# A change to a kernel

A Trainium2 kernel in Tile. Each change is traced through the code before it is run; then its result is given, and at the end why.

## The inputs

From the reference program:

~~~python
D_MODEL = 1024
BATCH = 1
SEQ = 512
DEPTH = 1
CHUNK = 64
D_MIX = D_MODEL
D_RNN = D_MIX // 2
RNN_BLOCKS = 8
RNN_BLOCK = D_RNN // RNN_BLOCKS
CONV_WIDTH = 4
RG_C = 8.0
N_HEADS = 8
HEAD_DIM = 64
D_ATTN = N_HEADS * HEAD_DIM
IDX_HEADS = 8
IDX_DIM = 64
TOPK_KEYS_MAX = 256
Q_BLOCK = 128
N_EXPERTS = 32
TOPK_EXPERTS = 4
D_FF = D_MODEL
SWIGLU_ALPHA = 1.702
SWIGLU_LIMIT = 7.0
MOE_BLOCK = 256
EPS = 1e-6
IN_SPLITS = [D_RNN, D_RNN, D_ATTN, D_ATTN, D_ATTN, IDX_HEADS * IDX_DIM, IDX_DIM, IDX_HEADS]
D_IN = sum(IN_SPLITS)
kernel_name = "hybrid_rglru_dsa_moe_adaln"
_drawn_inputs = setup_inputs
def setup_inputs(seed: int = 0) -> dict:
    key = jax.random.key(seed)
    ks = jax.random.split(key, 26)
    f32 = jnp.float32
    L = DEPTH
    def nrm(k, shape, scale):
        return jax.random.normal(k, shape, f32) * scale
    a_c = jax.random.uniform(ks[12], (L, D_RNN), f32, 0.81, 0.998)
    sig = a_c ** (1.0 / RG_C)
    return {
        "x": nrm(ks[0], (BATCH, SEQ, D_MODEL), 1.0),
        "c": nrm(ks[1], (BATCH, D_MODEL), 1.0),
        "w_ada": nrm(ks[2], (L, D_MODEL, 6 * D_MODEL), 0.5 * D_MODEL ** -0.5),
        "b_ada": nrm(ks[3], (L, 6 * D_MODEL), 0.02),
        "norm1_g": 1.0 + nrm(ks[4], (L, D_MODEL), 0.02),
        "w_in": nrm(ks[5], (L, D_MODEL, D_IN), D_MODEL ** -0.5),
        "conv_w": nrm(ks[6], (L, CONV_WIDTH, D_RNN), CONV_WIDTH ** -0.5),
        "conv_b": nrm(ks[7], (L, D_RNN), 0.02),
        "w_rg_a": nrm(ks[8], (L, RNN_BLOCKS, RNN_BLOCK, RNN_BLOCK), RNN_BLOCK ** -0.5),
        "b_rg_a": nrm(ks[9], (L, D_RNN), 0.02),
        "w_rg_x": nrm(ks[10], (L, RNN_BLOCKS, RNN_BLOCK, RNN_BLOCK), RNN_BLOCK ** -0.5),
        "b_rg_x": nrm(ks[11], (L, D_RNN), 0.02),
        "lru_lambda": jnp.log(sig) - jnp.log1p(-sig),
        "q_norm_g": 1.0 + nrm(ks[13], (L, HEAD_DIM), 0.02),
        "k_norm_g": 1.0 + nrm(ks[14], (L, HEAD_DIM), 0.02),
        "kidx_norm_g": 1.0 + nrm(ks[15], (L, IDX_DIM), 0.02),
        "rg_out_g": 1.0 + nrm(ks[16], (L, D_RNN), 0.02),
        "attn_out_g": 1.0 + nrm(ks[17], (L, D_ATTN), 0.02),
        "w_out": nrm(ks[18], (L, D_MIX, D_MODEL), D_MIX ** -0.5),
        "norm2_g": 1.0 + nrm(ks[19], (L, D_MODEL), 0.02),
        "w_router": nrm(ks[20], (L, D_MODEL, N_EXPERTS), D_MODEL ** -0.5),
        "b_router": nrm(ks[21], (L, N_EXPERTS), 0.01),
        "w1": nrm(ks[22], (L, N_EXPERTS, D_MODEL, 2 * D_FF), D_MODEL ** -0.5),
        "b1": nrm(ks[23], (L, N_EXPERTS, 2 * D_FF), 0.02),
        "w2": nrm(ks[24], (L, N_EXPERTS, D_FF, D_MODEL), D_FF ** -0.5),
        "b2": nrm(ks[25], (L, N_EXPERTS, D_MODEL), 0.02),
    }
def setup_inputs(seed=0):
    import zlib
    import numpy as np
    out = dict(_drawn_inputs(seed))
    spreads = {}
    factors = {'norm1_g': 3.487,
     'conv_b': 3.69,
     'b_rg_a': 8.0,
     'b_rg_x': 8.0,
     'q_norm_g': 8.0,
     'k_norm_g': 8.0,
     'kidx_norm_g': 4.812,
     'rg_out_g': 8.0,
     'attn_out_g': 8.0,
     'norm2_g': 3.954,
     'b_router': 7.618,
     'b1': 8.0,
     'b2': 43.744}
    for name, (base, spread) in spreads.items():
        noise = np.random.default_rng([zlib.crc32(name.encode()), seed]).standard_normal(out[name].shape)
        drawn = base * np.exp(spread * noise) if base else spread * noise
        out[name] = __import__('jax').numpy.asarray(drawn.astype(out[name].dtype))
    for name, factor in factors.items():
        out[name] = (out[name] * factor).astype(out[name].dtype)
    return out
~~~

## The kernel

This version passes the check below. Parts that the changes do not touch are left out, as marked.

~~~python
from contextlib import ExitStack
from functools import partial
import concourse.bass as bass
import concourse.tile as tile
from concourse import mybir
from concourse._compat import with_exitstack
F32 = mybir.dt.float32
F32R = mybir.dt.float32r
BF = mybir.dt.bfloat16
I32 = mybir.dt.int32
AF = mybir.ActivationFunctionType
OP = mybir.AluOpType
AX = mybir.AxisListType
PSUM = bass.MemoryType.PSUM
DRAM = bass.MemoryType.DRAM
S, D, H, HD, E, FF = 512, 1024, 8, 64, 32, 1024
NT = S // 128
KD = D // 128
EPS = 1e-6
NEG = -1.0e30
GONE = -3.0e38
LIMIT = 7.0
GLU_MAX = 6.9999532
CAP = 128
ARENA = 191
SLOT = 16
MAGIC = float(0x5F1FFFF9)
def at(ap, off, dims):
    return bass.AP(tensor=ap.tensor, offset=ap.offset + off, ap=dims)
@with_exitstack
def layer(ctx, tc, x, c, w_ada, b_ada, norm1_g, w_in, conv_w, conv_b, w_rg_a, b_rg_a, w_rg_x, b_rg_x,
# ... lines 32 to 34 left out
    V, A, T, G = nc.vector, nc.scalar, nc.tensor, nc.gpsimd
    dbg = dbg or {}
    def dump(name, t):
        if name in dbg:
            nc.gpsimd.dma_start(dbg[name], t)
    const = ctx.enter_context(tc.tile_pool(name="const", bufs=1))
    dram = ctx.enter_context(tc.tile_pool(name="dram", bufs=1, space=DRAM))
    psp = ctx.enter_context(tc.tile_pool(name="psp", bufs=1, space=PSUM))
    base = (nc.sbuf_usable_end - ARENA * 1024) // 1024 * 1024
    views = {}
    h2_d = dram.tile([S, D], F32, name="h2_d")
    mod_d = dram.tile([4, D], F32, name="mod_d")
    out_rows = out[0]
    bk = [psp.tile([128, 512], F32, name=f"bank{i}") for i in range(8)]
    turn = {}
    def bank(*which):
        n = turn[which] = turn.get(which, -1) + 1
        return bk[which[n % len(which)]]
    def mem(kb, *shape, dt=F32):
        n = 1
        for d in shape:
            n *= d
        key = (kb, n, dt)
        if key not in views:
            assert kb * 1024 % 32 == 0 and kb * 1024 + n * (2 if dt == BF else 4) <= nc.sbuf_usable_end - base
            views[key] = nc.alloc_sbuf_tensor_at(f"mem{len(views)}", [128, n], dt, offset=base + int(kb * 1024)).ap()
        v = views[key]
        if len(shape) > 1:
            names = "abcd"[:len(shape)]
            v = v.rearrange(f"p ({' '.join(names)}) -> p {' '.join(names)}", **dict(zip(names, shape)))
        return v
    def pair(kb, blocks, n, per, src):
        step = per * n / 256
        raw = [mem(kb + step * j, per, n) for j in range(blocks // per)]
        for j, t in enumerate(raw):
            src(t, slice(j * per, j * per + per))
        return raw, [mem(kb + step * j, per, n, dt=F32R) for j in range(blocks // per)]
    R = [SLOT * i for i in range(7)]
# ... lines 73 to 93 left out
    part = mem(R[6], NT, D)
# ... lines 95 to 98 left out
    G.iota(jp, pattern=[[1, 128]], base=0, channel_multiplier=-1)
    ident = const.tile([128, 128], F32)
    V.tensor_scalar(ident, jp, 0.0, None, op0=OP.is_equal)
    later = const.tile([128, 128], BF)
    V.tensor_scalar(later, jp, 0.0, None, op0=OP.is_gt)
    onesb = const.tile([128, 128], BF)
    V.memset(onesb, 1.0)
    ones = const.tile([128, 32], F32)
    V.memset(ones, 1.0)
    slots = const.tile([128, 128], BF)
    G.iota(slots, pattern=[[1, 128]], base=0, channel_multiplier=0, allow_small_or_imprecise_dtypes=True)
    tok = const.tile([128, NT], F32)
    G.iota(tok, pattern=[[128, NT]], base=0, channel_multiplier=1, allow_small_or_imprecise_dtypes=True)
    fold = const.tile([128, E], F32)
# ... lines 113 to 115 left out
    g2r = const.tile([128, D], F32)
    def rstd_of(ss, n, name, t=None):
        if t is None:
            t = const.tile([128, 3, ss.shape[-1]], F32, name=name, tag=name, bufs=2)
# ... lines 120 to 122 left out
        V.tensor_scalar(yi, v.bitcast(I32), 1, None, op0=OP.logical_shift_right)
# ... lines 124 to 128 left out
        return y
    def hilo(hi, lo, src, sub=None):
        A.copy(hi, src)
        (sub or V).tensor_sub(lo, src, hi)
    def mm3(p, ah, al, bh, bl, k, n):
        T.matmul(p, ah, bh, start=(k == 0), stop=False)
        T.matmul(p, al, bh, start=False, stop=False)
        T.matmul(p, ah, bl, start=False, stop=(k == n - 1))
    for i in range(NT):
        nc.sync.dma_start(xn[:, i], x[0, i * 128:(i + 1) * 128, :])
    cc = const.tile([128, KD], F32)
    nc.scalar.dma_start(cc, at(c, 0, [[KD, 128], [1, KD]]))
    bcols = const.tile([128, 3, KD], F32)
# ... lines 142 to 147 left out
    def load_ada(v, k, n):
        t = ada[2 * (1 - v) + k // 4]
        nc.sync.dma_start(t[:, k % 4:k % 4 + n], wa_v[:, k:k + n, v * D:(v + 1) * D])
# ... lines 151 to 155 left out
    for src, n in ((conv_w, 16), (conv_b, 4), (b_rg_a, 4), (b_rg_x, 4), (lru_lambda, 4), (rg_out_g, 4), (attn_out_g, 4)):
        nc.gpsimd.dma_start(sv[r0:r0 + n, :], at(src, 0, [[128, n], [1, 128]]))
        r0 += n
    for src in (q_norm_g, k_norm_g, kidx_norm_g):
        nc.gpsimd.dma_start(sv[r0:r0 + 1, :], at(src, 0, [[0, 1], [0, 2], [1, 64]]))
        r0 += 1
    def load_vki(t, ks):
        nc.sync.dma_start(t[:, :, 0:256], wi_v[:, ks, 2304:2560])
        nc.sync.dma_start(t[:, :, 256:328], wi_v[:, ks, 3072:3144])
    def load_in(kb, c0, n=512):
        return pair(kb, KD, n, 2, lambda t, ks: nc.sync.dma_start(t, wi_v[:, ks, c0:c0 + n]))
    def part_of(t, a, b):
        return [v[:, :, a:b] for v in t[0]], [v[:, :, a:b] for v in t[1]]
    ss = const.tile([128, NT], F32)
# ... lines 170 to 179 left out
    xT = [mem(112 + 2 * k, S) for k in range(4)] + [mem(131.375 + 2 * k, S) for k in range(4)]
# ... lines 181 to 185 left out
    cs = const.tile([128, KD], F32)
    A.activation(cs, cc, AF.Tanh, scale=0.5)
    V.scalar_tensor_tensor(cs, cs, 1.0, cc, op0=OP.add, op1=OP.mult)
# ... lines 189 to 200 left out
    A1 = const.tile([128, KD], F32)
    B1 = const.tile([128, KD], F32)
# ... lines 203 to 211 left out
    svt = const.tile([128, 43], F32)
# ... lines 213 to 223 left out
    coef = const.tile([128, 4], F32)
    A.activation(coef, svt[:, 28:32], AF.Exp, scale=-1.0)
    A.activation(coef, coef, AF.Ln, bias=1.0)
    V.tensor_scalar(coef, coef, -4.0, None, op0=OP.mult)
    npiece = [0]
    def split_in(raw, low, sub=None):
        npiece[0] += 1
        hi = mem(whi_at[(npiece[0] + 1) % 2], KD, raw[0].shape[2], dt=F32R)
        for q in range(4):
            hilo(hi[:, 2 * q:2 * q + 2], low[q], raw[q], sub)
        return hi, lambda k: low[k // 2][:, k % 2]
    def tok_piece(t, evac, sub=None):
        n = t[0][0].shape[2]
        hi, lo = split_in(*t, sub)
        for i in range(NT):
            p = bank(0, 1)
            sl = slice(i * 128, (i + 1) * 128)
            for k in range(KD):
                mm3(p[:, :n], hh[:, k, sl], hl[:, k, sl], hi[:, k, :], lo(k), k, KD)
            evac(i, p)
    def ch_piece(t, evac, b0, sub=None):
        hi, lo = split_in(*t, sub)
        for b in range(2):
            p = bank(0, 1)
            sl = slice(b * 128, (b + 1) * 128)
            for k in range(KD):
                mm3(p, hi[:, k, sl], lo(k)[:, sl], hh[:, k, :], hl[:, k, :], k, KD)
            evac(b0 + b, p)
    def halves(piece, t, evac, sub=None):
        for a in range(2):
            piece(part_of(t, 256 * a, 256 * a + 256), *evac(a), sub)
    def ev_vki(i, p):
        A.copy(zv[:, i, 256:512], p[:, 0:256])
        A.copy(kiwi[:, i, :], p[:, 256:328])
    def ev_tok(z, c0):
        return lambda i, p: A.copy(z[:, i, c0:c0 + 256], p[:, :256])
    def ev_qi(b, p):
        a, o = 2 * b, 2 * b + 1
        A.copy(qiT[0:64, a, :], p[0:64])
        V.tensor_sub(qiT[64:128, a, :], p[0:64], qiT[0:64, a, :])
        A.copy(qiT[64:128, o, :], p[64:128])
        V.tensor_sub(qiT[0:64, o, :], p[64:128], qiT[64:128, o, :])
    def ev_xr(b, p):
        A.copy(xrp[:, b, 3:], p)
    def ev_xg(b, p):
        A.copy(gx[:, b, :], p)
    hi, lo = split_in(*w_vki)
    ps = [bk[j] for j in (0, 1, 4, 5)]
    for third in range(2):
# ... lines 273 to 283 left out
    ssk = const.tile([128, NT], F32)
# ... lines 285 to 292 left out
    A.activation(kih, p, AF.Copy, scale=gki)
    V.scalar_tensor_tensor(kil, p, gki, kih, op0=OP.mult, op1=OP.subtract)
    wis = const.tile([128, NT, H], F32)
# ... lines 296 to 313 left out
    m8s = [[const.tile([128, 8], F32, name=f"m8{i}{j}") for j in range(2)] for i in range(1, NT)]
    def select(i, r):
        sc, m8 = mask[i], m8s[i - 1][r % 2]
        V.max(m8, sc)
        V.match_replace(sc, m8, sc, GONE)
        if r == 15:
            V.tensor_scalar(sc, sc, 0.5 * GONE, NEG, op0=OP.is_gt, op1=OP.mult)
# ... lines 321 to 323 left out
    def load_bd():
        G.memset(bd, 0.0)
        for g, w in enumerate((w_rg_a, w_rg_x)):
            for s in range(2):
                nc.sync.dma_start(bd[s * 64:(s + 1) * 64, g, :, s * 64:(s + 1) * 64],
                                    w[0, s::2].rearrange("b i j -> i b j"))
# ... lines 330 to 338 left out
        A.activation(m, pr, AF.Tanh, scale=0.5, bias=bra(b))
        A.activation(pi, pi, AF.Tanh, scale=0.5, bias=brx(b))
        V.scalar_tensor_tensor(u, pi, 1.0, u, op0=OP.add, op1=OP.mult)
        A.activation(a, m, AF.Exp, scale=coef[:, b:b + 1], bias=coef[:, b:b + 1])
        A.activation(m, m, AF.Tanh, scale=coef[:, b:b + 1], bias=coef[:, b:b + 1])
        A.activation(pr, a, AF.Square)
        V.scalar_tensor_tensor(m, pr, 1.0, m, op0=OP.add, op1=OP.mult)
    def rg_out():
        A.activation(rg_m, rg_m, AF.Sqrt, scale=-0.25)
        A.activation(gx, gx, AF.Gelu_apprx_tanh)
        for b in range(4):
            G.tensor_mul(rg_u[:, b], rg_u[:, b], rg_m[:, b])
            V.tensor_tensor_scan(yR[:, b], xrp[:, b, 3:], rg_u[:, b], 0.0, OP.mult, OP.add)
            G.tensor_mul(yR[:, b], gx[:, b], yR[:, b])
# ... lines 353 to 379 left out
    w_xg = load_in(R[2], 512)
    halves(ch_piece, w_xr, lambda a: (ev_xr, 2 * a), G)
    w_k = load_in(R[0], 1536)
    modulate(1)
    for b in range(4):
        rg_in(b)
    halves(ch_piece, w_xg, lambda a: (ev_xg, 2 * a), G)
    rg_out()
    brt = const.tile([128, E], F32)
    nc.scalar.dma_start(brt, at(b_router, 0, [[0, 128], [1, E]]))
    nc.scalar.dma_start(wrt, w_router[0].rearrange("(p k) e -> p k e", k=KD))
    b1h = const.tile([128, FF], F32R)
    b1f = mem(174.75, FF)
    for q in range(2):
        for s in range(2):
            nc.scalar.dma_start(b1f[64 * q + 32 * s:64 * q + 32 * s + 32], b1[0, :, q * FF:(q + 1) * FF])
    b1o = b1f.rearrange("p (f two) -> p f two", two=2)[:, :, 1]
    V.tensor_scalar(b1o, b1o, 1.0, None, op0=OP.add)
    A.copy(b1h, b1f)
    for q in range(2):
        s = slice(64 * q + 32, 64 * q + 64)
        V.tensor_sub(b1h[s], b1f[s], b1h[s])
# ... lines 402 to 405 left out
    def norm_heads(z, name, kb, tmp):
        sa = const.tile([128, NT * H], F32, name="sa" + name)
        for i in range(NT):
            sq = tmp[i % 2].rearrange("p (h d) -> p h d", h=H)
            A.activation(sq, z[:, i].rearrange("p (h d) -> p h d", h=H), AF.Square)
            V.reduce_sum(sa[:, i * H:(i + 1) * H], sq, axis=AX.X)
        return rstd_of(sa, HD, name, mem(kb, 3, NT * H)).rearrange("p (i h) -> p i h", i=NT)
    def prep_k(pr, r):
# ... lines 414 to 425 left out
    def prep_q(pr):
        p = bank(4, 5)
        for i in range(NT):
            T.transpose(p[:, i * 128:(i + 1) * 128], zq[:, i, pr * 128:(pr + 1) * 128], ident)
        for s in range(2):
            a, b = slice(64 * s, 64 * s + 64), slice(64 - 64 * s, 128 - 64 * s)
            h = 2 * pr + s
            A.activation(qT[a, h, :], p[a], AF.Copy, scale=gq[a])
            V.scalar_tensor_tensor(qT[b, h, :], p[a], gq[a], qT[a, h, :], op0=OP.mult, op1=OP.subtract)
    def rows_of(t, v):
        nc.sync.dma_start(t, at(mod_d, v * D, [[0, 128], [1, D]]))
    def split_out(a, kb, g):
        raw, low = wo[a]
        hi = mem(kb, 4, D, dt=F32R)
        for b in range(4):
            G.tensor_mul(raw[b][:, 0], raw[b][:, 0], g1r)
            A.activation(hi[:, b], raw[b][:, 0], AF.Copy, scale=g(b))
            V.scalar_tensor_tensor(low[b][:, 0], raw[b][:, 0], g(b), hi[:, b], op0=OP.mult, op1=OP.subtract)
        return hi, [v[:, 0] for v in low]
    ssA = const.tile([128, NT], F32)
# ... lines 446 to 462 left out
    def rg_out_tile(i, r, wh, wl):
        for n in range(2):
            p = bank(0, 1)
            ns = slice(n * 512, (n + 1) * 512)
            for b in range(4):
                sl = slice(i * 128, (i + 1) * 128)
                mm3(p, mh[:, b, sl], ml[:, b, sl], wh[:, b, ns], wl[b][:, ns], b, 4)
            V.scalar_tensor_tensor(part[:, i, ns], p, r[:, i:i + 1], part[:, i, ns], op0=OP.mult, op1=OP.add)
# ... lines 471 to 478 left out
    def load_wo(a):
        wo[a] = pair(R[2 * a], 4, D, 1, lambda t, bs: nc.sync.dma_start(t, wo_v[:, 4 * a + bs.start:4 * a + bs.stop]))
# ... lines 481 to 494 left out
    def attend(i):
# ... lines 496 to 498 left out
        sums = const.tile([128, 2, H], F32, name="sums", tag="sums", bufs=2)
        for h in range(H):
# ... lines 501 to 506 left out
            P, PT = Ps[natt[0] % 4], PTs[natt[0] % 4]
            low = const.tile([128, 1], F32, name="low", tag="low", bufs=4)
# ... lines 509 to 520 left out
    selb = const.tile([128, NT, E], BF)
    gts = const.tile([128, NT, E], F32)
    c0 = const.tile([128, E], F32)
    def router_weights():
        cols = const.tile([128, 2, KD], F32, name="cols2")
        for j in range(2):
            nc.sync.dma_start(cols[:, j, :], at(mod_d, (1 + j) * D, [[KD, 128], [1, KD]]))
        p = bank(7)
        for k in range(KD):
            T.matmul(p[:, :E], cols[:, 1, k:k + 1].to_broadcast([128, 128]), wrt[:, k, :], start=(k == 0), stop=(k == KD - 1))
        V.tensor_add(c0, p[:, :E], brt)
        V.tensor_mul(wrt, wrt, cols[:, 0, :, None].to_broadcast([128, KD, E]))
    def mix_tile(i, wh, wl):
        y = yB[:, i]
        ssB = const.tile([128, 1], F32, name="ssB", tag="ssB", bufs=2)
        A.activation(sqB, y, AF.Square, accum_out=ssB)
# ... lines 537 to 539 left out
        for b in range(4):
            T.transpose(p[:, b], y[:, b * 128:(b + 1) * 128], ident)
        hilo(bh, bl, p)
        o = part[:, i]
        for n in range(2):
            p = bank(0, 1)
            ns = slice(n * 512, (n + 1) * 512)
            for b in range(4):
                mm3(p, bh[:, b], bl[:, b], wh[:, b, ns], wl[b][:, ns], b, 4)
            V.scalar_tensor_tensor(o[:, ns], p, r, o[:, ns], op0=OP.mult, op1=OP.add)
        nc.sync.dma_start(out_rows[i * 128:(i + 1) * 128, :], o)
    def router_tile(i):
        o = part[:, i]
        x2T = mem(112 + 4 * (i % 2), KD, 128)
        h2 = mem(172 + 4 * (i % 2), D)
        for q in range(2):
            p = bank(4, 5)
            for k in range(4):
                T.transpose(p[:, k * 128:(k + 1) * 128], o[:, 4 * q + k::KD], ident)
            A.copy(x2T[:, 4 * q:4 * q + 4, :], p.rearrange("p (k t) -> p k t", k=4))
        ss2 = const.tile([128, 1], F32, name="ss2", tag="ss2", bufs=2)
        A.activation(h2, o, AF.Square, accum_out=ss2)
        p = bank(7)
        for k in range(KD):
            T.matmul(p[:, :E], x2T[:, k, :], wrt[:, k, :], start=(k == 0), stop=(k == KD - 1))
        r = rstd_of(ss2, D, "r2")
        lg = const.tile([128, E], F32, name="lgr", tag="lgr", bufs=2)
        V.scalar_tensor_tensor(lg, p[:, :E], r, c0, op0=OP.mult, op1=OP.add)
        if "logits" in dbg:
            nc.gpsimd.dma_start(dbg["logits"][i * 128:(i + 1) * 128, :], lg)
        m8 = const.tile([128, 12], F32, name="m8r", tag="m8r", bufs=2)
        V.max(m8[:, 0:8], lg)
        V.tensor_scalar(m8[:, 8:12], m8[:, 0:4], -1.0, None, op0=OP.mult)
        V.memset(m8[:, 4:8], 3.0e38)
        mr = const.tile([128, E], F32, name="mr", tag="mr", bufs=2)
        V.match_replace(mr, m8[:, 0:8], lg, GONE)
        V.tensor_scalar(selb[:, i, :], mr, 0.5 * GONE, None, op0=OP.is_lt)
        st = const.tile([128, 6], F32, name="str", tag="str", bufs=2)
        A.activation(st[:, 2:6], m8[:, 0:4], AF.Exp, bias=m8[:, 8:9], accum_out=st[:, 0:1])
        A.activation(lg, lg, AF.Exp, bias=m8[:, 8:9])
        for q in range(2):
            ns = slice(q * 512, (q + 1) * 512)
            V.scalar_tensor_tensor(h2[:, ns], o[:, ns], r, A2r[:, ns], op0=OP.mult, op1=OP.mult)
            (V if q else G).tensor_add(h2[:, ns], h2[:, ns], sh2r[:, ns])
        nc.sync.dma_start(h2_d[i * 128:(i + 1) * 128, :], h2)
        V.reciprocal(st[:, 1:2], st[:, 0:1])
        V.scalar_tensor_tensor(gts[:, i, :], lg, st[:, 1:2], selb[:, i, :], op0=OP.mult, op1=OP.mult)
# ... lines 587 to 605 left out
    pos = const.tile([128, NT, E], F32)
    pay = const.tile([128, NT, E, 5], BF)
# ... lines 608 to 631 left out
    cnt = const.tile([128, E], F32)
    pc = bank(2, 3)
    for j in range(NT):
        T.matmul(pc[:, :E], onesb, selb[:, j, :], start=(j == 0), stop=(j == NT - 1))
    V.tensor_copy(cnt, pc[:, :E])
    dump("gts", gts)
    dump("pos", pos)
    idx_all = const.tile([128, E], I32)
    gate_all = const.tile([128, E], F32)
    xgs = [mem(144, D), mem(112, D), mem(R[4], D)]
    ah, al = mem(116, KD, CAP, dt=F32R), mem(120, KD, CAP, dt=F32R)
    xhl = [(mem(124 + 8 * j, KD, CAP, dt=F32R), mem(128 + 8 * j, KD, CAP, dt=F32R)) for j in range(2)]
    act = mem(140, FF)
    hib = [mem(148 + 8 * j, 2 * FF, dt=F32R) for j in range(4)]
    y = mem(183, D)
    nhi = [0]
    nslot = [0]
    def hi_buf():
        nhi[0] += 1
        return hib[nhi[0] % 4]
    order = (0, 1, 3, 2, 5, 4, 6)
    def wslot(blocks, n, per, src):
        nslot[0] += 1
        return pair(R[order[(nslot[0] - 1) % 7]], blocks, n, per, lambda t, ks: nc.sync.dma_start(t, src(ks)))
    def route(e0, n, place=None, load=None):
        place = place or (lambda i, e: pos[:, i, e:e + 1])
        load = load or (lambda i, e: pay[:, i, e, :])
        p = bank(4, 5)
        for e in range(e0, e0 + n):
            oh = mem(181 + e % 2, NT, CAP, dt=BF)
            for i in range(NT):
                V.tensor_scalar(oh[:, i, :], slots, place(i, e), None, op0=OP.is_equal)
            for i in range(NT):
                T.matmul(p[:, (e - e0) * 8:(e - e0) * 8 + 5], oh[:, i, :], load(i, e),
                         start=(i == 0), stop=(i == NT - 1))
        v = const.tile([128, 8, 5], F32, name="rtv", tag="rtv", bufs=2)
        V.tensor_copy(v[:, :n], p[:, :8 * n].rearrange("p (n c) -> p n c", c=8)[:, :, 0:5])
        V.scalar_tensor_tensor(idx_all[:, e0:e0 + n], v[:, :n, 0], 128.0, v[:, :n, 1], op0=OP.mult, op1=OP.add)
        V.tensor_add(v[:, :n, 2], v[:, :n, 2], v[:, :n, 3])
        V.tensor_add(gate_all[:, e0:e0 + n], v[:, :n, 2], v[:, :n, 4])
    def gather(e, to):
        G.indirect_dma_start(out=xgs[to], out_offset=None, in_=h2_d,
                             in_offset=bass.IndirectOffsetOnAxis(ap=idx_all[:, e:e + 1], axis=0))
    def turn_x(e, frm):
        xh, xl = xhl[e % 2]
        for q in range(2):
            p = bank(4, 5).rearrange("p (k t) -> p k t", k=4)
            for k in range(4):
                T.transpose(p[:, k, :], xgs[frm][:, 4 * q + k::KD], ident)
            hilo(xh[:, 4 * q:4 * q + 4], xl[:, 4 * q:4 * q + 4], p)
    w1_v = w1[0].rearrange("e (p k) n -> e p k n", k=KD)
    w2_v = w2[0].rearrange("e (p k) n -> e p k n", k=KD)
    def pick(e, q, sel):
        V.tensor_add(sel, ident[:, 64 * q + e:64 * q + e + 1].to_broadcast([128, CAP]),
                     ident[:, 64 * q + 32 + e:64 * q + 33 + e].to_broadcast([128, CAP]))
    def up_third(pu, xh, k, lo):
        for n in range(4):
            T.matmul(pu[n], xh[:, k, :], lo[:, n * 512:(n + 1) * 512], start=False, stop=(k == KD - 1))
    def down_third(py, k, lo):
        for m in range(2):
            for n in range(2):
                T.matmul(py[n], ah[:, k + m, :], lo[:, m * D + n * 512:m * D + (n + 1) * 512], start=False,
                         stop=(k + m == KD - 1))
    def up(e, pick=pick, src=lambda e: w1_v[e]):
        xh, xl = xhl[e % 2]
        pu = bk[0:4]
        for q in range(2):
            sel = mem(180 + 0.5 * q, CAP, dt=F32R)
            pick(e, q, sel)
            for n in range(2):
                T.matmul(pu[2 * q + n], sel, b1h[:, n * 512:(n + 1) * 512], start=True, stop=False)
        for q in range(4):
            raw, low = wslot(2, 2 * FF, 1, lambda ks: src(e)[:, 2 * q + ks.start:2 * q + ks.stop, :])
            for j in range(2):
                k = 2 * q + j
                hi, lo = hi_buf(), low[j][:, 0]
                A.copy(hi, raw[j][:, 0])
                if k in (2, 6):
                    G.tensor_sub(lo, raw[j][:, 0], hi)
                else:
                    V.tensor_sub(lo, raw[j][:, 0], hi)
                for n in range(4):
                    T.matmul(pu[n], xh[:, k, :], hi[:, n * 512:(n + 1) * 512], start=False, stop=False)
                for n in range(4):
                    T.matmul(pu[n], xl[:, k, :], hi[:, n * 512:(n + 1) * 512], start=False, stop=False)
                if k:
                    third()
                third = partial(up_third, pu, xh, k, lo)
        third()
        for n in range(4):
            u = pu[n].rearrange("p (f two) -> p f two", two=2)
            sl = slice(n * 256, (n + 1) * 256)
            A.activation(act[:, sl], u[:, :, 0], AF.Gelu_apprx_sigmoid)
            V.tensor_scalar(u[:, :, 1], u[:, :, 1], LIMIT + 1.0, 1.0 - LIMIT, op0=OP.min, op1=OP.max)
            V.scalar_tensor_tensor(act[:, sl], act[:, sl], GLU_MAX, u[:, :, 1], op0=OP.min, op1=OP.mult)
    def turn_act(e):
        for q in range(2):
            p = bank(4, 5).rearrange("p (k t) -> p k t", k=4)
            for k in range(4):
                T.transpose(p[:, k, :], act[:, 4 * q + k::KD], ident)
            hilo(ah[:, 4 * q:4 * q + 4], al[:, 4 * q:4 * q + 4], p)
    def down(e, pick=pick, src=lambda e: w2_v[e]):
        py = bk[0:2] if e == E - 1 else bk[6:8]
        sel = mem(191, CAP, dt=F32R)
        pick(e, 0, sel)
        for n in range(2):
            T.matmul(py[n], sel[0:64], b2h[0:64, n * 512:(n + 1) * 512], start=True, stop=False)
        for q in range(2):
            raw, low = wslot(4, D, 2, lambda ks: src(e)[:, 4 * q + ks.start:4 * q + ks.stop, :])
            for j in range(2):
                r, lo = [v[j].rearrange("p m n -> p (m n)") for v in (raw, low)]
                hi = hi_buf()
                A.copy(hi, r)
                V.tensor_sub(lo, r, hi)
                for m in range(2):
                    k = 4 * q + 2 * j + m
                    sl = [slice(m * D + n * 512, m * D + (n + 1) * 512) for n in range(2)]
                    for n in range(2):
                        T.matmul(py[n], ah[:, k, :], hi[:, sl[n]], start=False, stop=False)
                    for n in range(2):
                        T.matmul(py[n], al[:, k, :], hi[:, sl[n]], start=False, stop=False)
                if q + j:
                    third()
                third = partial(down_third, py, 4 * q + 2 * j, lo)
        third()
        for n in range(2):
            sl = slice(n * 512, (n + 1) * 512)
            V.scalar_tensor_tensor(y[:, sl], py[n], gate_all[:, e:e + 1], g2r[:, sl], op0=OP.mult, op1=OP.mult)
        G.indirect_dma_start(out=out_rows, out_offset=bass.IndirectOffsetOnAxis(ap=idx_all[:, e:e + 1], axis=0),
                             in_=y, in_offset=None, compute_op=OP.add)
    b2h = mem(187, D, dt=F32R)
    b2f = mem(183, D)
    for j in range(2):
        nc.scalar.dma_start(b2f[32 * j:32 * j + 32], b2[0])
    A.copy(b2h[0:64], b2f[0:64])
    V.tensor_sub(b2h[32:64], b2f[32:64], b2h[32:64])
# ... lines 768 to 773 left out
    for e in range(E):
        if e % 4 == 1 and e + 3 < E:
            route(e + 3, 4)
        up(e)
        if e + 1 < E:
            turn_x(e + 1, (e + 1) % 2)
        if e + 3 < E:
            gather(e + 3, (e + 1) % 2)
        if e:
            down(e - 1)
        turn_act(e)
    down(E - 1)
    nb = const.tile([128, E], F32)
    upto = const.tile([128, E], F32)
    wk = mem(112, E)
    ones_e = mem(112.25, E)
    V.memset(ones_e, 1.0)
    V.tensor_scalar(nb, cnt, float(CAP), None, op0=OP.is_gt)
    for j in range(2, S // CAP):
        V.tensor_scalar(wk, cnt, float(j * CAP), None, op0=OP.is_gt)
        V.tensor_add(nb, nb, wk)
    V.tensor_tensor_scan(upto, ones_e, nb, 0.0, OP.mult, OP.add)
    more = const.tile([128, 1], I32)
    V.tensor_copy(more, upto[:, E - 1:E])
    now = const.tile([128, 1], F32)
    V.memset(now, 0.0)
    half = const.tile([128, 2], F32)
    V.memset(half, 0.0)
    V.memset(half[0:64, 0:1], 1.0)
    V.memset(half[64:128, 1:2], 1.0)
    blocks = nc.values_load(more[0:1, 0:1], min_val=0, max_val=S * 4 // (CAP + 1))
    with tc.For_i(0, blocks, 1):
        col = const.tile([128, 4], F32)
        ei = const.tile([128, 1], I32)
        hot = mem(112.5, E)
        V.tensor_scalar(wk, upto, now, None, op0=OP.is_le)
        V.reduce_sum(col[:, 0:1], wk, axis=AX.X)
        V.tensor_mul(wk, wk, nb)
        V.reduce_sum(col[:, 1:2], wk, axis=AX.X)
        V.tensor_sub(col[:, 2:3], col[:, 1:2], now)
        V.tensor_scalar(col[:, 2:3], col[:, 2:3], -1.0, float(CAP), op0=OP.add, op1=OP.mult)
        V.tensor_scalar(now, now, 1.0, None, op0=OP.add)
        V.tensor_copy(ei, col[:, 0:1])
        V.tensor_scalar(hot, slots[:, 0:E], col[:, 0:1], None, op0=OP.is_equal)
        V.tensor_mul(wk, hot, fold)
        V.reduce_sum(col[:, 3:4], wk, axis=AX.X)
        posE = mem(113, NT)
        payE = mem(113.5, NT, 5, dt=BF)
        for i in range(NT):
            V.tensor_mul(wk, hot, pos[:, i, :])
            V.reduce_sum(posE[:, i:i + 1], wk, axis=AX.X)
            for m in range(5):
                V.tensor_mul(wk, hot, pay[:, i, :, m])
                V.reduce_sum(col[:, 1:2], wk, axis=AX.X)
                V.tensor_copy(payE[:, i, m:m + 1], col[:, 1:2])
        V.tensor_scalar(posE, posE, col[:, 2:3], None, op0=OP.add)
        ev = nc.values_load(ei[0:1, 0:1], engines=[mybir.EngineType.SP], min_val=0, max_val=E - 1)
        def pick_e(e, q, sel):
            V.tensor_scalar(col[:, 1:2], half[:, q:q + 1], col[:, 3:4], None, op0=OP.mult)
            V.tensor_copy(sel, col[:, 1:2].to_broadcast([128, CAP]))
        route(0, 1, lambda i, e: posE[:, i:i + 1], lambda i, e: payE[:, i, :])
        gather(0, 0)
        turn_x(0, 0)
        up(0, pick_e, lambda e: w1[0, bass.ds(ev, 1)].rearrange("e (p k) n -> p (e k) n", k=KD))
        turn_act(0)
        down(0, pick_e, lambda e: w2[0, bass.ds(ev, 1)].rearrange("e (p k) n -> p (e k) n", k=KD))
_INS = ['x', 'c', 'w_ada', 'b_ada', 'norm1_g', 'w_in', 'conv_w', 'conv_b', 'w_rg_a', 'b_rg_a', 'w_rg_x', 'b_rg_x',
        'lru_lambda', 'q_norm_g', 'k_norm_g', 'kidx_norm_g', 'rg_out_g', 'attn_out_g', 'w_out', 'norm2_g',
        'w_router', 'b_router', 'w1', 'b1', 'w2', 'b2']
def kernel(**inputs):
    import numpy as np
    import concourse.bacc as bacc
    from concourse.bass_utils import run_bass_kernel_spmd
    nc = bacc.Bacc("TRN2", target_bir_lowering=False, num_devices=1)
    arrays, args = {}, []
    for name in _INS:
        a = np.ascontiguousarray(inputs[name])
        arrays[f"in_{name}_dram"] = a
        args.append(nc.dram_tensor(f"in_{name}_dram", a.shape, mybir.dt.from_np(a.dtype), kind="ExternalInput").ap())
    args.append(nc.dram_tensor("out_0_dram", (1, S, D), F32, kind="ExternalOutput").ap())
# ... lines 854 to 858 left out
~~~

## The check

Each version is built for the chip and then run in the instruction-level simulator with its race detector on. The run must end, and the outputs must be finite and agree with the reference within bounds. A version can fail by a data race, a semaphore race, a deadlock, NaN or inf, wrong values, a read of memory that it has not written, or a refusal by the build. The simulator fills memory that was never written with NaN and refuses most reads of bytes that still belong to an earlier tile. Tile gives a tile its slot at its first write; tiles of one tag take their slots in the order in which the code first writes them, while other ready work may be reordered; a deadlock over slots is found when the kernel is built.

## Change 1, to the kernel above

~~~diff
--- before.py
+++ after.py
@@ -388,17 +388,11 @@
     brt = const.tile([128, E], F32)
     nc.scalar.dma_start(brt, at(b_router, 0, [[0, 128], [1, E]]))
     nc.scalar.dma_start(wrt, w_router[0].rearrange("(p k) e -> p k e", k=KD))
-    b1h = const.tile([128, FF], F32R)
-    b1f = mem(174.75, FF)
-    for q in range(2):
-        for s in range(2):
-            nc.scalar.dma_start(b1f[64 * q + 32 * s:64 * q + 32 * s + 32], b1[0, :, q * FF:(q + 1) * FF])
-    b1o = b1f.rearrange("p (f two) -> p f two", two=2)[:, :, 1]
+    b1q = const.tile([128, 512], F32)
+    for n in range(4):
+        nc.scalar.dma_start(b1q[32 * n:32 * n + 32], b1[0, :, n * 512:(n + 1) * 512])
+    b1o = b1q.rearrange("p (f two) -> p f two", two=2)[:, :, 1]
     V.tensor_scalar(b1o, b1o, 1.0, None, op0=OP.add)
-    A.copy(b1h, b1f)
-    for q in range(2):
-        s = slice(64 * q + 32, 64 * q + 64)
-        V.tensor_sub(b1h[s], b1f[s], b1h[s])
     w_v = load_in(R[1], 2048, 256)
     dump("gx", gx)
     dump("xr", xrp)
@@ -547,7 +541,6 @@
             for b in range(4):
                 mm3(p, bh[:, b], bl[:, b], wh[:, b, ns], wl[b][:, ns], b, 4)
             V.scalar_tensor_tensor(o[:, ns], p, r, o[:, ns], op0=OP.mult, op1=OP.add)
-        nc.sync.dma_start(out_rows[i * 128:(i + 1) * 128, :], o)
     def router_tile(i):
         o = part[:, i]
         x2T = mem(112 + 4 * (i % 2), KD, 128)
@@ -636,23 +629,58 @@
     V.tensor_copy(cnt, pc[:, :E])
     dump("gts", gts)
     dump("pos", pos)
+    NB, BT = CAP // 32, 32
     idx_all = const.tile([128, E], I32)
-    gate_all = const.tile([128, E], F32)
-    xgs = [mem(144, D), mem(112, D), mem(R[4], D)]
-    ah, al = mem(116, KD, CAP, dt=F32R), mem(120, KD, CAP, dt=F32R)
-    xhl = [(mem(124 + 8 * j, KD, CAP, dt=F32R), mem(128 + 8 * j, KD, CAP, dt=F32R)) for j in range(2)]
-    act = mem(140, FF)
-    hib = [mem(148 + 8 * j, 2 * FF, dt=F32R) for j in range(4)]
-    y = mem(183, D)
-    nhi = [0]
+    idx_h = const.tile([128, 2, E], I32)
+    gate_h = const.tile([128, 2, E], F32)
+    nblk = const.tile([128, E], F32)
+    wk0 = const.tile([128, E], F32)
+    pows = const.tile([128, 8], F32)
+    packed = const.tile([128, E // 8], F32)
+    packi = const.tile([128, E // 8], I32)
+    spread = const.tile([128, 2, 2, 2, BT], F32)
+    mvec = const.tile([128, 1], F32)
+    xgs = [mem(144, D), mem(112, D), mem(116, D)]
+    xTs = [mem(124 + 4 * j, KD, CAP) for j in range(2)]
+    aT = mem(132, NB, 2, 128)
+    biasb = [mem(136 + 2 * j, 512) for j in range(2)]
+    act = mem(140, NB, 256)
+    ys = [mem(120 + 2 * j, 512) for j in range(2)]
+    g2h = mem(187, 512)
+    b2f = mem(183, D)
+    gT = mem(189, S)
     nslot = [0]
-    def hi_buf():
-        nhi[0] += 1
-        return hib[nhi[0] % 4]
-    order = (0, 1, 3, 2, 5, 4, 6)
-    def wslot(blocks, n, per, src):
+    slots_at = (R[0], R[1], R[3], R[2], R[5], R[4], R[6], 148, 164)
+    out_half = out_rows.rearrange("s (m n) -> (s m) n", m=2)
+    V.tensor_scalar(nblk, cnt, float(BT), None, op0=OP.is_gt)
+    for j in range(2, NB):
+        V.tensor_scalar(wk0, cnt, float(j * BT), None, op0=OP.is_gt)
+        V.tensor_add(nblk, nblk, wk0)
+    for j in range(8):
+        G.memset(pows[:, j:j + 1], float(4 ** j))
+    V.tensor_mul(nblk.rearrange("p (g j) -> p g j", j=8), nblk.rearrange("p (g j) -> p g j", j=8),
+                 pows[:, None, :].to_broadcast([128, E // 8, 8]))
+    V.reduce_sum(packed, nblk.rearrange("p (g j) -> p g j", j=8), axis=AX.X)
+    V.tensor_copy(packi, packed)
+    for m in range(2):
+        G.tensor_copy(spread[:, :, :, m, :], ident.rearrange("p (r b t) -> p r b t", r=2, b=2))
+    for j in range(4):
+        G.memset(mvec[32 * j:32 * j + 32], float(j % 2))
+    for j in range(2):
+        nc.scalar.dma_start(g2h[64 * j:64 * j + 64, :], at(mod_d, 3 * D, [[512, 2], [0, 32], [1, 512]]))
+    codes = {}
+    def arm_of(e):
+        g, j = e // 8, e % 8
+        if g not in codes:
+            codes[g] = nc.values_load(packi[0:1, g:g + 1], engines=[mybir.EngineType.PE], min_val=0, max_val=4 ** 8 - 1)
+        return {mybir.EngineType.PE: (codes[g] >> (2 * j)) & 3}
+    def wslot(blocks, n, src):
         nslot[0] += 1
-        return pair(R[order[(nslot[0] - 1) % 7]], blocks, n, per, lambda t, ks: nc.sync.dma_start(t, src(ks)))
+        kb = slots_at[(nslot[0] - 1) % len(slots_at)]
+        t = [mem(kb + 8 * j, blocks, n) for j in range(2)]
+        for j in range(2):
+            nc.sync.dma_start(t[j], src(j))
+        return t
     def route(e0, n, place=None, load=None):
         place = place or (lambda i, e: pos[:, i, e:e + 1])
         load = load or (lambda i, e: pay[:, i, e, :])
@@ -665,124 +693,117 @@
                 T.matmul(p[:, (e - e0) * 8:(e - e0) * 8 + 5], oh[:, i, :], load(i, e),
                          start=(i == 0), stop=(i == NT - 1))
         v = const.tile([128, 8, 5], F32, name="rtv", tag="rtv", bufs=2)
+        tg = const.tile([128, 2, 8], F32, name="rtg", tag="rtg", bufs=2)
         V.tensor_copy(v[:, :n], p[:, :8 * n].rearrange("p (n c) -> p n c", c=8)[:, :, 0:5])
-        V.scalar_tensor_tensor(idx_all[:, e0:e0 + n], v[:, :n, 0], 128.0, v[:, :n, 1], op0=OP.mult, op1=OP.add)
+        V.scalar_tensor_tensor(tg[:, 0, :n], v[:, :n, 0], 128.0, v[:, :n, 1], op0=OP.mult, op1=OP.add)
+        V.tensor_copy(idx_all[:, e0:e0 + n], tg[:, 0, :n])
         V.tensor_add(v[:, :n, 2], v[:, :n, 2], v[:, :n, 3])
-        V.tensor_add(gate_all[:, e0:e0 + n], v[:, :n, 2], v[:, :n, 4])
+        V.tensor_add(tg[:, 1, :n], v[:, :n, 2], v[:, :n, 4])
+        p = bank(4, 5)
+        for r in range(2):
+            T.matmul(p[:, 16 * r:16 * r + 16], spread[:, r].rearrange("p b m t -> p (b m t)"),
+                     tg.rearrange("p c e -> p (c e)"), start=True, stop=True)
+        u = p[:, 0:32].rearrange("p (r c e) -> p r c e", r=2, c=2)
+        V.tensor_scalar(idx_h[:, :, e0:e0 + n], u[:, :, 0, :n], 2.0, mvec, op0=OP.mult, op1=OP.add)
+        V.tensor_copy(gate_h[:, :, e0:e0 + n], u[:, :, 1, :n])
     def gather(e, to):
         G.indirect_dma_start(out=xgs[to], out_offset=None, in_=h2_d,
                              in_offset=bass.IndirectOffsetOnAxis(ap=idx_all[:, e:e + 1], axis=0))
     def turn_x(e, frm):
-        xh, xl = xhl[e % 2]
         for q in range(2):
             p = bank(4, 5).rearrange("p (k t) -> p k t", k=4)
             for k in range(4):
                 T.transpose(p[:, k, :], xgs[frm][:, 4 * q + k::KD], ident)
-            hilo(xh[:, 4 * q:4 * q + 4], xl[:, 4 * q:4 * q + 4], p)
+            (V.tensor_copy if q else A.copy)(xTs[e % 2][:, 4 * q:4 * q + 4], p)
+    def bias(e, cols):
+        p = bank(4, 5)
+        for n in range(4):
+            T.matmul(p[32 * n:32 * n + 32, :], cols(n).to_broadcast([128, 32]), b1q, start=True, stop=True)
+        A.copy(biasb[e % 2], p)
     w1_v = w1[0].rearrange("e (p k) n -> e p k n", k=KD)
-    w2_v = w2[0].rearrange("e (p k) n -> e p k n", k=KD)
-    def pick(e, q, sel):
-        V.tensor_add(sel, ident[:, 64 * q + e:64 * q + e + 1].to_broadcast([128, CAP]),
-                     ident[:, 64 * q + 32 + e:64 * q + 33 + e].to_broadcast([128, CAP]))
-    def up_third(pu, xh, k, lo):
+    w2_v = w2[0].rearrange("e (n p c) d -> e p n c d", n=4, c=2)
+    def load_up(src):
+        return [t for q in range(4) for t in wslot(1, 2 * FF, lambda j: src[:, 2 * q + j:2 * q + j + 1, :])]
+    def load_down(src):
+        return [t for q in range(2) for t in wslot(2, D, lambda j: src[:, 2 * q + j])]
+    def up_blocks(e, w, blocks):
+        xT = xTs[e % 2]
+        for k in range(KD):
+            for b in range(blocks):
+                for n in range(4):
+                    T.matmul(bk[b][32 * n:32 * n + 32, :], xT[:, k, BT * b:BT * b + BT], w[k][:, 0, n * 512:(n + 1) * 512],
+                             start=(k == 0), stop=(k == KD - 1))
+    def glu(e):
+        for b in range(NB):
+            V.tensor_add(bk[b], bk[b], biasb[e % 2])
+            u = bk[b].rearrange("p (f two) -> p f two", two=2)
+            A.activation(act[:, b], u[:, :, 0], AF.Gelu_apprx_sigmoid)
+            V.tensor_scalar(u[:, :, 1], u[:, :, 1], LIMIT + 1.0, 1.0 - LIMIT, op0=OP.min, op1=OP.max)
+            V.scalar_tensor_tensor(act[:, b], act[:, b], GLU_MAX, u[:, :, 1], op0=OP.min, op1=OP.mult)
+    def turn_act():
+        for r in range(2):
+            p = bank(4, 5).rearrange("p (b c t) -> p b c t", b=2, c=2)
+            for b in range(2):
+                for c in range(2):
+                    T.transpose(p[:, b, c], act[:, 2 * r + b, c::2], ident)
+            (V.tensor_copy if r else A.copy)(aT[:, 2 * r:2 * r + 2], p)
+    def down_pairs(w, pairs):
         for n in range(4):
-            T.matmul(pu[n], xh[:, k, :], lo[:, n * 512:(n + 1) * 512], start=False, stop=(k == KD - 1))
-    def down_third(py, k, lo):
-        for m in range(2):
+            for c in range(2):
+                for r in range(pairs):
+                    for b in range(2):
+                        for m in range(2):
+                            o = 64 * b + 32 * m
+                            T.matmul(bk[6 + r][o:o + 32, :], aT[:, 2 * r + b, c, BT * n:BT * n + BT],
+                                     w[n][:, c, m * 512:(m + 1) * 512], start=(n + c == 0), stop=(n + c == 4))
+    def add_out(e):
+        for r in range(2):
+            V.scalar_tensor_tensor(ys[r], bk[6 + r], gate_h[:, r, e:e + 1], g2h, op0=OP.mult, op1=OP.mult)
+            G.indirect_dma_start(out=out_half, out_offset=bass.IndirectOffsetOnAxis(ap=idx_h[:, r, e:e + 1], axis=0),
+                                 in_=ys[r], in_offset=None, compute_op=OP.add)
+    def gated_bias():
+        nc.scalar.dma_start(b2f[0:E], b2[0])
+        V.tensor_mul(b2f[0:E], b2f[0:E], g2r[0:E])
+        p = bank(2, 3)
+        for i in range(NT):
+            T.transpose(p[0:E, i * 128:(i + 1) * 128], gts[:, i, :], ident)
+        A.copy(gT[0:E], p[0:E])
+        for i in range(NT):
             for n in range(2):
-                T.matmul(py[n], ah[:, k + m, :], lo[:, m * D + n * 512:m * D + (n + 1) * 512], start=False,
-                         stop=(k + m == KD - 1))
-    def up(e, pick=pick, src=lambda e: w1_v[e]):
-        xh, xl = xhl[e % 2]
-        pu = bk[0:4]
-        for q in range(2):
-            sel = mem(180 + 0.5 * q, CAP, dt=F32R)
-            pick(e, q, sel)
-            for n in range(2):
-                T.matmul(pu[2 * q + n], sel, b1h[:, n * 512:(n + 1) * 512], start=True, stop=False)
-        for q in range(4):
-            raw, low = wslot(2, 2 * FF, 1, lambda ks: src(e)[:, 2 * q + ks.start:2 * q + ks.stop, :])
-            for j in range(2):
-                k = 2 * q + j
-                hi, lo = hi_buf(), low[j][:, 0]
-                A.copy(hi, raw[j][:, 0])
-                if k in (2, 6):
-                    G.tensor_sub(lo, raw[j][:, 0], hi)
-                else:
-                    V.tensor_sub(lo, raw[j][:, 0], hi)
-                for n in range(4):
-                    T.matmul(pu[n], xh[:, k, :], hi[:, n * 512:(n + 1) * 512], start=False, stop=False)
-                for n in range(4):
-                    T.matmul(pu[n], xl[:, k, :], hi[:, n * 512:(n + 1) * 512], start=False, stop=False)
-                if k:
-                    third()
-                third = partial(up_third, pu, xh, k, lo)
-        third()
-        for n in range(4):
-            u = pu[n].rearrange("p (f two) -> p f two", two=2)
-            sl = slice(n * 256, (n + 1) * 256)
-            A.activation(act[:, sl], u[:, :, 0], AF.Gelu_apprx_sigmoid)
-            V.tensor_scalar(u[:, :, 1], u[:, :, 1], LIMIT + 1.0, 1.0 - LIMIT, op0=OP.min, op1=OP.max)
-            V.scalar_tensor_tensor(act[:, sl], act[:, sl], GLU_MAX, u[:, :, 1], op0=OP.min, op1=OP.mult)
-    def turn_act(e):
-        for q in range(2):
-            p = bank(4, 5).rearrange("p (k t) -> p k t", k=4)
-            for k in range(4):
-                T.transpose(p[:, k, :], act[:, 4 * q + k::KD], ident)
-            hilo(ah[:, 4 * q:4 * q + 4], al[:, 4 * q:4 * q + 4], p)
-    def down(e, pick=pick, src=lambda e: w2_v[e]):
-        py = bk[0:2] if e == E - 1 else bk[6:8]
-        sel = mem(191, CAP, dt=F32R)
-        pick(e, 0, sel)
-        for n in range(2):
-            T.matmul(py[n], sel[0:64], b2h[0:64, n * 512:(n + 1) * 512], start=True, stop=False)
-        for q in range(2):
-            raw, low = wslot(4, D, 2, lambda ks: src(e)[:, 4 * q + ks.start:4 * q + ks.stop, :])
-            for j in range(2):
-                r, lo = [v[j].rearrange("p m n -> p (m n)") for v in (raw, low)]
-                hi = hi_buf()
-                A.copy(hi, r)
-                V.tensor_sub(lo, r, hi)
-                for m in range(2):
-                    k = 4 * q + 2 * j + m
-                    sl = [slice(m * D + n * 512, m * D + (n + 1) * 512) for n in range(2)]
-                    for n in range(2):
-                        T.matmul(py[n], ah[:, k, :], hi[:, sl[n]], start=False, stop=False)
-                    for n in range(2):
-                        T.matmul(py[n], al[:, k, :], hi[:, sl[n]], start=False, stop=False)
-                if q + j:
-                    third()
-                third = partial(down_third, py, 4 * q + 2 * j, lo)
-        third()
-        for n in range(2):
-            sl = slice(n * 512, (n + 1) * 512)
-            V.scalar_tensor_tensor(y[:, sl], py[n], gate_all[:, e:e + 1], g2r[:, sl], op0=OP.mult, op1=OP.mult)
-        G.indirect_dma_start(out=out_rows, out_offset=bass.IndirectOffsetOnAxis(ap=idx_all[:, e:e + 1], axis=0),
-                             in_=y, in_offset=None, compute_op=OP.add)
-    b2h = mem(187, D, dt=F32R)
-    b2f = mem(183, D)
-    for j in range(2):
-        nc.scalar.dma_start(b2f[32 * j:32 * j + 32], b2[0])
-    A.copy(b2h[0:64], b2f[0:64])
-    V.tensor_sub(b2h[32:64], b2f[32:64], b2h[32:64])
+                p = bank(2, 3)
+                ns = slice(n * 512, (n + 1) * 512)
+                T.matmul(p, gT[0:E, i * 128:(i + 1) * 128], b2f[0:E, ns], start=True, stop=True)
+                V.tensor_add(part[:, i, ns], part[:, i, ns], p)
+            nc.scalar.dma_start(out_rows[i * 128:(i + 1) * 128, :], part[:, i])
     route(0, 1)
     gather(0, 2)
     route(1, 3)
     turn_x(0, 2)
     gather(1, 1)
     gather(2, 0)
-    for e in range(E):
+    gated_bias()
+    ident_cols = lambda e: lambda n: ident[:, 32 * n + e:32 * n + e + 1]
+    bias(0, ident_cols(0))
+    for e in range(E + 1):
+        if e < E:
+            w = load_up(w1_v[e])
+            for arm in tc.Switch(arm_of(e), NB):
+                up_blocks(e, w, arm + 1)
+            glu(e)
         if e % 4 == 1 and e + 3 < E:
             route(e + 3, 4)
-        up(e)
         if e + 1 < E:
             turn_x(e + 1, (e + 1) % 2)
+            bias(e + 1, ident_cols(e + 1))
         if e + 3 < E:
             gather(e + 3, (e + 1) % 2)
         if e:
-            down(e - 1)
-        turn_act(e)
-    down(E - 1)
+            w = load_down(w2_v[e - 1])
+            for arm in tc.Switch(arm_of(e - 1), NB):
+                down_pairs(w, arm // 2 + 1)
+            add_out(e - 1)
+        if e < E:
+            turn_act()
     nb = const.tile([128, E], F32)
     upto = const.tile([128, E], F32)
     wk = mem(112, E)
@@ -797,13 +818,14 @@
     V.tensor_copy(more, upto[:, E - 1:E])
     now = const.tile([128, 1], F32)
     V.memset(now, 0.0)
-    half = const.tile([128, 2], F32)
-    V.memset(half, 0.0)
-    V.memset(half[0:64, 0:1], 1.0)
-    V.memset(half[64:128, 1:2], 1.0)
+    quart = const.tile([128, 4], F32)
+    V.memset(quart, 0.0)
+    for n in range(4):
+        V.memset(quart[32 * n:32 * n + 32, n:n + 1], 1.0)
     blocks = nc.values_load(more[0:1, 0:1], min_val=0, max_val=S * 4 // (CAP + 1))
     with tc.For_i(0, blocks, 1):
         col = const.tile([128, 4], F32)
+        sel = const.tile([128, 4], F32)
         ei = const.tile([128, 1], I32)
         hot = mem(112.5, E)
         V.tensor_scalar(wk, upto, now, None, op0=OP.is_le)
@@ -817,6 +839,7 @@
         V.tensor_scalar(hot, slots[:, 0:E], col[:, 0:1], None, op0=OP.is_equal)
         V.tensor_mul(wk, hot, fold)
         V.reduce_sum(col[:, 3:4], wk, axis=AX.X)
+        V.tensor_scalar(sel, quart, col[:, 3:4], None, op0=OP.mult)
         posE = mem(113, NT)
         payE = mem(113.5, NT, 5, dt=BF)
         for i in range(NT):
@@ -828,15 +851,15 @@
                 V.tensor_copy(payE[:, i, m:m + 1], col[:, 1:2])
         V.tensor_scalar(posE, posE, col[:, 2:3], None, op0=OP.add)
         ev = nc.values_load(ei[0:1, 0:1], engines=[mybir.EngineType.SP], min_val=0, max_val=E - 1)
-        def pick_e(e, q, sel):
-            V.tensor_scalar(col[:, 1:2], half[:, q:q + 1], col[:, 3:4], None, op0=OP.mult)
-            V.tensor_copy(sel, col[:, 1:2].to_broadcast([128, CAP]))
         route(0, 1, lambda i, e: posE[:, i:i + 1], lambda i, e: payE[:, i, :])
         gather(0, 0)
         turn_x(0, 0)
-        up(0, pick_e, lambda e: w1[0, bass.ds(ev, 1)].rearrange("e (p k) n -> p (e k) n", k=KD))
-        turn_act(0)
-        down(0, pick_e, lambda e: w2[0, bass.ds(ev, 1)].rearrange("e (p k) n -> p (e k) n", k=KD))
+        bias(0, lambda n: sel[:, n:n + 1])
+        up_blocks(0, load_up(w1[0, bass.ds(ev, 1)].rearrange("e (p k) n -> p (e k) n", k=KD)), NB)
+        glu(0)
+        turn_act()
+        down_pairs(load_down(w2[0, bass.ds(ev, 1)].rearrange("e (n p c) d -> p (e n) c d", n=4, c=2)), 2)
+        add_out(0)
 _INS = ['x', 'c', 'w_ada', 'b_ada', 'norm1_g', 'w_in', 'conv_w', 'conv_b', 'w_rg_a', 'b_rg_a', 'w_rg_x', 'b_rg_x',
         'lru_lambda', 'q_norm_g', 'k_norm_g', 'kidx_norm_g', 'rg_out_g', 'attn_out_g', 'w_out', 'norm2_g',
         'w_router', 'b_router', 'w1', 'b1', 'w2', 'b2']
~~~

### Trace

1. The hunks in order.
- Hunk 1: `b1h` and `b1f` give way to `b1q` [128, 512], where partition 32n+e holds `b1[e, 512n:512n+512]`.
- Hunk 2: the store to `out_rows` leaves `mix_tile`.
- Hunk 3: new const tiles (`idx_h`, `gate_h`, `nblk`, `packi`, `spread`, `mvec`), a new arena map, nine weight slots, `arm_of`, and the `g2h` load.
- Hunk 4: `route` gains `tg` (tag `rtg`, bufs=2) and two matmuls into `bank(4, 5)`. Also new or rewritten are `bias`, `up_blocks` (banks 0-3), `glu`, `turn_act`, `down_pairs` (banks 6, 7), `add_out`, `gated_bias` (banks 2, 3) and `tc.Switch` on PE.
- Hunks 5 to 7: `quart` and `sel` replace `half`, and the overflow loop calls the new helpers.

2. Do arena buffers overlap? In KiB: `xgs[1]` 112-116, `xgs[2]` 116-120, `ys` 120-124, `xTs` 124-132, `aT` 132-136, `biasb` 136-140, `act` 140-144, `xgs[0]` 144-148, slots 148-180, `oh` 181-183, `b2f` 183-187, `g2h` 187-189, `gT` 189-191. `gT` ends at 189·1024 + 2048 = 195584 = 191·1024, and `base` leaves at least that much. The ranges are disjoint. Slot `R[6]` is `part`, first refilled at the seventh `wslot` call, which is traced after the reads in `gated_bias()`.

3. Const pool in bytes per partition. Removed: 4096 + 128 + 32 = 4256. Added: `b1q` 2048, `spread` 1024, `idx_h` and `gate_h` 512, `nblk` and `wk0` 256, four small tiles 128, `rtg` 128, `quart` and `sel` 64, total 4160. The pool shrinks by 96 bytes.

4. Arm code. `nblk` counts j in 1..3 with `cnt > 32j`, so it lies in 0..3. Eight base-4 digits sum to at most 65535, which fp32 holds exactly. With cnt = 20, arm is 0: one block, one pair. With cnt = 70, arm is 2: three blocks, two pairs. With cnt = 140, arm is 3, and the remainder goes to the overflow loop. Every occupied slot is covered.

5. Who writes `tg` before the matmul reads it? The tile is `[128, 2, 8]`. Its writes are `V.scalar_tensor_tensor(tg[:, 0, :n], ...)` and `V.tensor_add(tg[:, 1, :n], ...)`. The read is `tg.rearrange("p c e -> p (c e)")`, all 16 columns, as the moving operand.
- `route(0, 1)`: n = 1, first slot. Flat columns 0 and 8 are written; 1-7 and 9-15 are read unwritten.
- `route(1, 3)`: second slot. Columns 0-2 and 8-10 are written; ten columns are unwritten.
- `route(4, 4)` through `route(28, 4)`: columns 4-7 and 12-15 are never written.
- In the overflow loop n = 1 again, and columns 1-3 then hold an earlier tile's bytes, if the loop runs.

No call has n = 8 and no memset covers `tg`. The neighbouring tile `v` is touched only as `v[:, :n]`, so this whole-tile read is new. Each moving column feeds only its own output column, and the later reads take `u[:, :, 0, :n]` and `u[:, :, 1, :n]`, so the NaN columns in PSUM do not reach `idx_h` or `gate_h`. The read itself, of 14 unwritten columns on 128 partitions, occurs in the first `route` call on every schedule.

6. The `spread` mapping. `spread[p, r, b, m, t] = ident[p, 64r+32b+t]`, written for both m. Output partition 64b+32m+t therefore receives slot 64r+32b+t. `mvec` is j % 2 per quadrant, which equals m, and `2·token + m` is the row of `out_half`. The r = 1 matmul with `start=True` clears the bank's bits and leaves columns 0-15 intact, and nothing accumulates afterwards. The mapping is consistent.

7. Accumulation groups. `up_blocks` opens four groups per bank on partitions 0, 32, 64 and 96, each with `start=(k == 0)`. The Trainium skill, "PSUM — Partial Sum Buffer", states that groups in different quadrants of one bank are independent. In `down_pairs`, `n + c == 0` holds only at (0, 0) and `n + c == 4` only at (3, 1), the eighth and last term. The Trainium skill, "TensorE: Matmul & The Clock Gate", lists 0, 32, 64 and 96 as column tile positions taken from the output's start partition. All of these matmuls contract over 128 rows, so they share one row tile.

8. Index algebra. `act[32n+t, b, f]` is feature 256n+f of slot 32b+t. The transpose of `c::2` puts feature 256n+2p+c on partition p, which matches `(n p c)`, and `w[n]` is `src[:, 2q+j]` with n = 2q+j. `w[k]` is row 8p+k, matching `xgs[frm][:, 4*q+k::KD]`. `bias` selects partition 32n+e of `b1q`. The `g2h` load has 64·512 elements on each side, with halves in the order m = 0, 1. The lines that write row 3 of `mod_d` and `fold` are left out.

9. Skipped blocks. `glu` reads banks 0-3 whatever the arm. Banks 0 and 1 were written whole in `mix_tile`, and banks 2 and 3 by the eight matmuls of `gated_bias`, so the stale values are finite, and they meet a gate of 0. `add_out` reads `bk[7]` whole even when pairs = 1. The printed earlier writes to bank 7 cover only `p[:, :E]`; whether `attend` or `scores` fills it is left out. This is a possible later fault that depends on expert 0 having at most 64 tokens.

10. Engine legality. `V.tensor_add(bk[b], bk[b], biasb[...])` and the `ys` instruction each take one PSUM tensor input. In the new code GpSimd's compute writes only the SBUF tiles `pows`, `spread` and `mvec`, and no GpSimd operand is in PSUM. PSUM writes are fp32. How the builder places waits around a PE-only `tc.Switch` is something the Trainium skill does not say.

11. The moved store. `out_rows` is now first written in `gated_bias`, for all four row tiles, and that is traced before the first `add_out`. Both name the same DRAM tensor, which gives Tile the dependency. The `b2` term is added once per token through `gts`, and the per-expert bias matmul is gone, so it is counted once. Whether empty slots repeat an index in the scatter rests on the left-out lines that compute `pos`; the Trainium skill, "DMA: Bandwidth & Descriptors", warns that with a repeated index one writer wins on the chip. That would arise only after step 5.

12. Weighing. No printed line shows a build refusal. The earliest certain fault is the matmul in `route(0, 1)`, which reads 14 columns of `tg` that nothing wrote; it precedes `gated_bias`, the switches and the scatter. The stale read of `bk[7]` is possible and later. The forecast is a stop on the read of unwritten memory. A report of NaN at the same matmul is the next most likely form, and a pass needs that read to be tolerated.

Verdict before the run: it reads memory that it has not written, or goes out of bounds (chance of passing: 13 in 100).

### Result

The version read memory that it had not written, or went out of bounds.

~~~text
RuntimeError: Attempt to read data for sbuf tensor rtg_3079 (id: 259) accessed memory that's partially uninitialized
~~~

## Trying a fix

Step 5 found it: `rtg_3079` is the `rtg` tile `tg`, partially uninitialized when `route(0, 1)` feeds all 16 columns to the matmul after writing two. Zeroing `tg` covers every n. The whole read of `bk[7]` in step 9 risks the same slip, so that bank is zeroed before the expert loop.

~~~diff
--- before.py
+++ after.py
@@ -695,4 +695,5 @@
         v = const.tile([128, 8, 5], F32, name="rtv", tag="rtv", bufs=2)
         tg = const.tile([128, 2, 8], F32, name="rtg", tag="rtg", bufs=2)
+        V.memset(tg, 0.0)
         V.tensor_copy(v[:, :n], p[:, :8 * n].rearrange("p (n c) -> p n c", c=8)[:, :, 0:5])
         V.scalar_tensor_tensor(tg[:, 0, :n], v[:, :n, 0], 128.0, v[:, :n, 1], op0=OP.mult, op1=OP.add)
@@ -784,4 +785,5 @@
     gated_bias()
     ident_cols = lambda e: lambda n: ident[:, 32 * n + e:32 * n + e + 1]
+    V.memset(bk[7], 0.0)
     bias(0, ident_cols(0))
     for e in range(E + 1):
~~~

Every `tg` is filled before its two matmuls, and the real columns are written after the memset, so the values kept are unchanged. `bk[7]` is finite even if expert 0 takes one pair, and later matmuls there overwrite with `start=True`. No space is added. The remaining risk is a fault that the first stop hid, in the `tc.Switch` arms, the half-row scatter or the left-out lines. A pass is more likely than not. Chance of passing: 70 in 100.

The patched version passed the check.

The run confirms the repair of `tg`: the message is gone and the whole check passes. The patched version was not run on a chip. The memset removes the unwritten read and leaves every value used later unchanged, so for `tg` it only quiets the check; it gives up no part of the change. The `V.memset(bk[7], 0.0)` was never tested alone, so its need is not proven; it guards against what left-out lines may not fill, and puts one more write before the bank's first pairs.

## Why change 1 failed

The rule comes from the message: for a matmul's operand, the simulator refuses an SBUF read whose range is partly uninitialized, whether or not the result is used. Before the change there was no such tile, and `v` was read only as `v[:, :n]`. By the code only the checker objects, since only `u[:, :, 0, :n]` and `u[:, :, 1, :n]` are read afterwards. This was not run on a chip.

The trace in hindsight. Step 5 decided it, and step 12's doubt about the form is settled: the read is refused before any NaN report. Step 8 rested on left-out lines for `mod_d` and `fold`, and step 10 left the waits around `tc.Switch` open. The patched version keeps the PE-only switch and the half-row scatter, and the check accepts both on these inputs. It also zeroes `bk[7]`, so the runs do not settle step 9's doubt about what fills that bank.

To carry over. When a new scratch tile is sized for a maximum (8) but written as `[:n]`, compare every read's range with the written range for the smallest n of any call. A matmul operand made by flattening the whole tile reads the unwritten columns even when their outputs are discarded.
